# A change to a kernel

A Trainium2 kernel in Tile. Each change is traced through the code before it is run; then its result is given, and at the end why.

## The inputs

From the reference program:

~~~python
D_MODEL = 1024
BATCH = 1
SEQ = 2048
DEPTH = 1
DEC_BATCH = 1
DEC_SEQ = 2048
PAST_LEN = 128
HEAD_DIM = 64
A_HEADS = 8
A_KV_HEADS = 2
A_GROUP = A_HEADS // A_KV_HEADS
B_HEADS = 8
A_WIDTH = A_HEADS * HEAD_DIM
A_KV_WIDTH = A_KV_HEADS * HEAD_DIM
B_WIDTH = B_HEADS * HEAD_DIM
MIX_WIDTH = A_WIDTH + B_WIDTH
WINDOW = 128
A_BLOCK = 128
ROT_DIM = HEAD_DIM // 4
ROPE_THETA = 500000.0
GRID_W = 64
NA_ROWS_MAX = 8
NA_COLS = 16
NA_COL_BLOCK = 16
NA_KEY_COLS = 32
NA_N_COL_BLOCKS = GRID_W // NA_COL_BLOCK
PLE_DIM = 256
EPS = 1e-6
IN_WIDTHS = (A_WIDTH, A_KV_WIDTH, A_KV_WIDTH, A_WIDTH, B_WIDTH, B_WIDTH, B_WIDTH, B_WIDTH)
IN_WIDTH = sum(IN_WIDTHS)
IN_SPLITS = [int(v) for v in np.cumsum(IN_WIDTHS)[:-1]]
kernel_name = 'hymba_style_window_gqa_neighbourhood_encoder'
_drawn_inputs = setup_inputs
def setup_inputs(seed: int = 0) -> dict:
    key = jax.random.key(seed)
    ks = jax.random.split(key, 16)
    f32 = jnp.float32
    nrm = jax.random.normal
    return {
        'x_prompt': nrm(ks[0], (BATCH, SEQ, D_MODEL), f32),
        'x_sample': nrm(ks[1], (DEC_BATCH, DEC_SEQ, D_MODEL), f32),
        'p_prompt': nrm(ks[2], (DEPTH, BATCH, SEQ, PLE_DIM), f32),
        'p_sample': nrm(ks[3], (DEPTH, DEC_BATCH, DEC_SEQ, PLE_DIM), f32),
        'norm_w': 1.0 + 0.02 * nrm(ks[4], (DEPTH, D_MODEL), f32),
        'w_in': nrm(ks[5], (DEPTH, D_MODEL, IN_WIDTH), f32) * D_MODEL ** -0.5,
        'q_norm_a': 1.0 + 0.02 * nrm(ks[6], (DEPTH, HEAD_DIM), f32),
        'k_norm_a': 1.0 + 0.02 * nrm(ks[7], (DEPTH, HEAD_DIM), f32),
        'sink_a': 0.5 * nrm(ks[8], (DEPTH, A_HEADS), f32),
        'q_norm_b': 1.0 + 0.02 * nrm(ks[9], (DEPTH, HEAD_DIM), f32),
        'k_norm_b': 1.0 + 0.02 * nrm(ks[10], (DEPTH, HEAD_DIM), f32),
        'rpb_b': 0.1 * nrm(ks[11], (DEPTH, B_HEADS, 2 * NA_ROWS_MAX - 1, 2 * NA_COLS - 1), f32),
        'w_out': nrm(ks[12], (DEPTH, MIX_WIDTH, D_MODEL), f32) * MIX_WIDTH ** -0.5,
        'w_ple': nrm(ks[13], (DEPTH, PLE_DIM, D_MODEL), f32) * PLE_DIM ** -0.5,
        'w_ple_gate': nrm(ks[14], (DEPTH, D_MODEL, D_MODEL), f32) * D_MODEL ** -0.5,
    }
def setup_inputs(seed=0):
    import zlib
    import numpy as np
    out = dict(_drawn_inputs(seed))
    spreads = {}
    factors = {'norm_w': 8.0,
     'q_norm_a': 8.0,
     'k_norm_a': 8.0,
     'sink_a': 8.0,
     'q_norm_b': 8.0,
     'k_norm_b': 8.0,
     'rpb_b': 8.0,
     'p_prompt': 3.543,
     'p_sample': 3.551,
     'w_ple': 3.537,
     'w_ple_gate': 5.069}
    for name, (base, spread) in spreads.items():
        noise = np.random.default_rng([zlib.crc32(name.encode()), seed]).standard_normal(out[name].shape)
        drawn = base * np.exp(spread * noise) if base else spread * noise
        out[name] = jnp.asarray(drawn.astype(out[name].dtype))
    for name, factor in factors.items():
        out[name] = (out[name] * factor).astype(out[name].dtype)
    return out
~~~

## The kernel

This version passes the check below. Parts that the changes do not touch are left out, as marked.

~~~python
from contextlib import ExitStack
from functools import partial
from itertools import chain, islice
import numpy as np
import concourse.bass as bass
import concourse.tile as tile
from concourse import mybir
from concourse.masks import make_identity
F32 = mybir.dt.float32
F32R = mybir.dt.float32r
AF = mybir.ActivationFunctionType
ALU = mybir.AluOpType
AX = mybir.AxisListType
SEQ = 2048
DM = 1024
NT = SEQ // 128
KT = DM // 128
HD = 64
# ... lines 19 to 21 left out
COL_WIN = {0: (0, 24), 1: (8, 32), 2: (24, 32), 3: (40, 24)}
def window(b, cb):
    c0, nc_ = COL_WIN[cb]
    r0, wide, narrow = ROW_WIN[b]
    nr = wide if nc_ == 32 else narrow
    rows = 5 if nr == 15 else 4
    return r0, nr, c0, nc_, rows
# ... lines 29 to 32 left out
def query_rows(b, cb, j):
    r0, _, _, _, rows = window(b, cb)
    k0 = r0 + rows * j
    see = [r for r in range(8) if k0 - 7 <= min(max(8 * b + r - 4, 0), 24) <= k0 + rows - 1]
# ... lines 37 to 46 left out
PSB = {"pj": 3, "sc": 3, "ms": 2}
PSM = {"pt": "sc"}
SB = 5
KA = 33
PX = (14, 20)
PN = (6, 9)
PG = (3, 6)
PV = 21
PD = 9
PC = 6
PA = 4
PW = 13
PR = 14
PB = (26, 30)
TAIL = 8100
HOLD = {"wa": 20, "wb": 12, "wp": 0}
TW = 512
NU = SEQ // TW
AHEAD = 5
# ... lines 66 to 74 stand in the diff
    (0.00, 1, "sc", 0), (0.03, 1, "sc", 1), (0.07, 1, "sc", 2), (0.09, 0, "po", 2), (0.11, 1, "sc", 3), (0.16, 0, "po", 3),
    (0.16, 1, "exp", 0), (0.24, 0, "fin", 0), (0.35, 1, "prep", 0),
    (0.45, 1, "pt", 0), (0.52, 1, "pt", 1), (0.60, 1, "pt", 2), (0.66, 1, "po", 0), (0.74, 1, "pt", 3), (0.80, 1, "po", 1),
)
def emit(ctx, tc, io):
    nc = tc.nc
    dram = ctx.enter_context(tc.tile_pool(name="dram", bufs=1, space=bass.MemoryType.DRAM))
    cp = ctx.enter_context(tc.tile_pool(name="const", bufs=1))
    pp = ctx.enter_context(tc.tile_pool(name="psum", bufs=2, space=bass.MemoryType.PSUM))
    def ptile(shape, tag, name):
        tag = PSM.get(tag, tag)
        return pp.tile(shape, F32, tag=tag, name=name, bufs=PSB[tag])
    ident = cp.tile([128, 128], F32, tag="ident", name="ident")
    make_identity(nc, ident)
    rowwise = cp.tile([128, 128], F32, tag="rowwise", name="rowwise")
    nc.gpsimd.tensor_copy(rowwise.rearrange("p (r c) -> p r c", c=16), ident.rearrange("p (c r) -> p r c", r=8))
    nw = cp.tile([128, KT], F32, tag="nw", name="nw")
    nc.scalar.dma_start(nw, io["norm_w"])
    ms_a = cp.tile([128, 2 * NT], F32, tag="ms_a", name="ms_a")
    rs_b = cp.tile([128, 2 * NT], F32, tag="rs_b", name="rs_b")
    hr_b = cp.tile([128, 2 * NT], F32, tag="hr_b", name="hr_b")
# ... lines 96 to 99 left out
    nc.scalar.dma_start(wkt, io["qk_norms"])
# ... lines 101 to 105 left out
    main = ctx.enter_context(tc.tile_pool(name="main", bufs=1))
# ... lines 107 to 111 left out
    def rsqrt(v, y, n):
        nc.gpsimd.tensor_tensor(out=y, in0=v, in1=power.broadcast_to([128, n]), op=ALU.pow)
    copies = []
    def copied(src, rows, width):
        n = src.shape[1]
        d = dram.tile([rows, n], F32, tag=src.tensor.name + "_c", name=src.tensor.name + "_c")
        copies.extend((d[128 * j:128 * j + 128, c:c + width], src[128 * j:128 * j + 128, c:c + width])
                      for c in range(0, n, width) for j in range(rows // 128))
        return d
    def split_w(w, raw, sc, pin=lambda ins: ins):
        if sc is not None:
            pin(nc.scalar.activation(w[:, 0], raw, AF.Copy, scale=sc))
            pin(nc.vector.scalar_tensor_tensor(out=w[:, 1], in0=raw, scalar=sc, in1=w[:, 0].bitcast(F32),
                                               op0=ALU.mult, op1=ALU.subtract))
        else:
            pin(nc.scalar.copy(w[:, 0], raw))
            pin(nc.vector.tensor_tensor(out=w[:, 1], in0=raw, in1=w[:, 0].bitcast(F32), op=ALU.subtract))
# ... lines 129 to 140 left out
    def w_block(half, tag, j):
# ... lines 142 to 146 left out
        c0 = 1280 + 1024 * half + (512 if tag == "wb" else 0)
        return io["w_in"][128 * j:128 * j + 128, c0:c0 + 512]
    def load_w(half, tag):
        ws = []
        hold[0], step[0] = HOLD[tag], 4
        for j in range(KT):
# ... lines 153 to 155 left out
            else:
                raw = w[:, 1].bitcast(F32)
                nc.sync.dma_start(raw, plain_d[half, tag, j])
                jobs.append((f"{tag}{j}", partial(split_w, w, raw, nw[:, j:j + 1], P)))
            ws.append(w)
        return ws
    pre, due = [], []
    def presplit(load):
        if load:
# ... lines 165 to 167 left out
            if to_split:
# ... lines 169 to 171 left out
                due.append((to_split.pop(0), pre[0], 2 + pre[1] % 2))
                key, t, slot = due[0]
                nc.sync.dma_start(t[:, slot].bitcast(F32), w_block(*key))
        elif due:
            key, t, slot = due[0]
            raw, sc = t[:, slot].bitcast(F32), nw[:, key[2]:key[2] + 1]
            if key[0] in ("p", "o"):
                behind(nc.scalar.copy(t[:, 0], raw))
                behind(nc.vector.tensor_tensor(out=t[:, 1], in0=raw, in1=t[:, 0].bitcast(F32), op=ALU.subtract))
            else:
                behind(nc.scalar.activation(t[:, 0], raw, AF.Copy, scale=sc))
                behind(nc.vector.scalar_tensor_tensor(out=t[:, 1], in0=raw, scalar=sc, in1=t[:, 0].bitcast(F32),
                                                      op0=ALU.mult, op1=ALU.subtract))
# ... lines 185 to 188 left out
    def load_first(st, j, c, n):
        k = st.shape[1]
        nc.sync.dma_start(st[:, :, :n], io["w_in"][128 * j:128 * (j + k), c:c + n].rearrange("(j p) c -> p j c", p=128))
        return [st[:, i, :n] for i in range(k)]
    last_pe = []
    def pinned(ins):
        if last_pe:
            tc.add_manual_dep(ins.ins, last_pe.pop().name,
                              mybir.DependencyInfo(mybir.DependencyClass.NoSync, mybir.DependencyReason.DATA),
                              reason="tensor engine order")
        last_pe.append(ins.ins)
    def behind(ins):
        tc.add_manual_dep(ins.ins, last_pe[-1].name,
                          mybir.DependencyInfo(mybir.DependencyClass.NoSync, mybir.DependencyReason.DATA),
                          reason="behind the product")
    def mm(out, lhsT, rhs, start, stop):
        pinned(nc.tensor.matmul(out, lhsT, rhs, start=start, stop=stop))
    def tr(out, in_, eye=ident):
        pinned(nc.tensor.transpose(out, in_, eye))
    def project(ps, xr, w, cost):
        for k in range(KT):
# ... lines 210 to 223 stand in the diff
            yield
# ... lines 225 to 232 stand in the diff
            es = ap.tile([128, 4], F32, tag="es", name="es", bufs=3)
# ... lines 234 to 240 stand in the diff
        nc.gpsimd.tensor_tensor(out=g2, in0=gs.rearrange("p (h d) -> p h d", h=4),
                                in1=rd.unsqueeze(2).broadcast_to([128, 4, HD]), op=ALU.mult)
        sm["g2"] = g2.rearrange("p h d -> p (h d)")
        yield
    def split_q(pqt, q1, q2, part):
        a, z = 64 * part, 64 - 64 * part
        pin = P if part else lambda ins: ins
        pin(nc.scalar.copy(q1[part][a:a + 64], pqt[a:a + 64]))
        yield True
        pin(nc.vector.tensor_tensor(out=q2[part][a:a + 64], in0=pqt[a:a + 64], in1=q1[part][a:a + 64].bitcast(F32),
                                    op=ALU.subtract))
        nc.gpsimd.tensor_copy(q1[part][z:z + 64], q1[part][a:a + 64])
        yield True
    ab_stack = ctx.enter_context(ExitStack())
    ap = ab_stack.enter_context(tc.tile_pool(name="ab", bufs=1))
# ... lines 256 to 260 left out
    def load_block(key, tag, bufs):
        kind, f, i = key
        staged[key] = main.tile([128, 512], F32, tag=tag, name="st" + kind, bufs=bufs)
        if kind == "n":
            s, t = divmod(f, NT)
            src = io["x_n"][s][128 * t:128 * t + 128]
        else:
            src = io["x_a"][f] if f < 2 * NT else io["x_b"][f % (2 * NT)]
        nc.sync.dma_start(staged[key], src[:, 512 * i:512 * i + 512])
    def load_next():
        key = next(loads, None)
        if key is not None:
            load_block(key, "stage", 2)
    xt, stats = {}, {}
    def split(f, i, pin=lambda ins: ins, low=nc.gpsimd):
        if f >= 6 * NT:
            return
        if i == 0:
            xt[f] = main.tile([128, 2, KT, 128], F32R, tag="xr", name="xr", bufs=2)
        raw = staged.pop(("x", f, i)).rearrange("p (k t) -> p k t", k=4)
        hi, lo = (xt[f][:, a, 4 * i:4 * i + 4] for a in range(2))
        pin(nc.scalar.copy(hi, raw))
        low.tensor_tensor(out=lo, in0=raw, in1=hi.bitcast(F32), op=ALU.subtract)
        if f > 1:
            load_next()
    def square(f, i):
# ... lines 287 to 293 left out
        sqr = nc.scalar.activation(xn, xn, AF.Square, accum_out=ssq[:, 10 + i:11 + i])
# ... lines 295 to 303 left out
    warm = ap.tile([128, 512], F32R, tag="ot", name="warm", bufs=2)
    nc.vector.memset(warm.bitcast(F32), 0.0)
    ps = ptile([128, 512], "ms", "pwarm")
    for i in range(8):
        mm(ps, warm[:, :128], warm, True, True)
    wx = big([128, KT, 2, 256], F32R, "wx")
    w_q, w_g = ([main.tile([128, 2, 512], F32R, tag=f"{t}{j}", name=f"{t}{j}", bufs=1) for j in range(KT)]
                for t in ("wa", "wb"))
    st = [main.tile([128, 4, 256], F32, tag="p_t", name="ws", bufs=3) for _ in range(2)]
    raws_x, raws_q, raws_g = [], [], []
    for i in range(2):
        load_block(("x", 0, i), "stage", 2)
        raws_x += load_first(st[0][:, 2 * i:2 * i + 2], 2 * i, 0, 256)
    for i in range(2):
        raws_x += load_first(st[1][:, 2 * i:2 * i + 2], 4 + 2 * i, 0, 256)
    for i in range(2):
        load_block(("x", 1, i), "s", SB)
    raws_q += load_first(main.tile([128, 2, 512], F32, tag="p_t", name="ws", bufs=3), 0, 256, 512)
    raw = ap.tile([128, 4, 512], F32, tag="raw", name="ws", bufs=1)
    raws_q += load_first(raw[:, 0:2], 2, 256, 512)
    for i in range(2):
        load_block(("n", 0, i), "s", SB)
    raws_q += load_first(raw[:, 2:4], 4, 256, 512)
    cs = main.tile([128, 2, NT, 16], F32, tag="s", name="cs", bufs=SB)
    nc.sync.dma_start(cs, io["rope"])
    rw = ap.tile([128, 4, 16], F32, tag="rw", name="rw")
    nc.sync.dma_start(rw, io["rope_w"].partition_broadcast(128))
    for i in range(2):
        split(0, i, low=nc.vector)
# ... lines 333 to 340 left out
    raws_q += load_first(main.tile([128, 2, 512], F32, tag="p_t", name="ws", bufs=3), 6, 256, 512)
# ... lines 342 to 344 left out
        square(0, i)
    for i in range(2):
        square(1, i)
    blocks = [(half, tag, j) for half in range(2) for tag in ("wa", "wb") for j in range(KT)]
    parts_d = {(half, tag, j): dram.tile([128, 2, 512], F32, tag=f"sp_{half}{tag}{j}", name=f"sp_{half}{tag}{j}")
               for half, tag, j in blocks if half == 0 or tag == "wa" or j % 2 == 0}
    for half, tag, j in [("p", m, j) for m in range(2) for j in range(2)] + \
            [("o", name, j) for name in ("a11", "a12", "a22") for j in range(4)]:
        parts_d[half, tag, j] = dram.tile([128, 2, 512], F32, tag=f"sp_{half}{tag}{j}", name=f"sp_{half}{tag}{j}")
    to_split = list(parts_d)
    plain_d = {}
    for key in blocks:
        if key not in parts_d:
            plain_d[key] = dram.tile([128, 512], F32, tag="pl_%d%s%d" % key, name="pl_%d%s%d" % key)
            copies.append((plain_d[key], w_block(*key)))
# ... lines 360 to 366 stand in the diff
        nc.vector.tensor_tensor(out=tab[i // 2][:, i % 2], in0=cs[:, i % 2],
                                in1=rw[:, i].unsqueeze(1).broadcast_to([128, NT, 16]), op=ALU.mult)
    for j in (0, 2):
# ... lines 370 to 376 stand in the diff
    ks_a = big([128, 2, SEQ], F32R, "ks_a")
    vv = big([128, NT, 2, 2, HD], F32R, "vv")
    q2s = []
    for i in range(2):
        t = ap.tile([128, 2, 512], F32R, tag=f"q2{i}", name=f"q2{i}")
        nc.gpsimd.memset(t[64:128, 0].bitcast(F32), 0.0)
        nc.gpsimd.memset(t[0:64, 1].bitcast(F32), 0.0)
        q2s.append(t)
    ks_b, w_b, held = [], {}, {}
    v_d = {(half, s, cb): dram.tile([32, COL_WIN[cb][1], 4, 2, HD], F32, tag=f"v_d{half}{s}{cb}", name=f"v_d{half}{s}{cb}")
           for half in range(2) for s in range(2) for cb in range(4)}
    HS, HG, HN = {PX[0]: 0, PX[1]: 1}, {PG[0]: 0, PG[1]: 1}, {PN[0]: 0, PN[1]: 1}
    late = []
    last = {2 * NT - 2: 48, 4 * NT - 2: 24, 6 * NT - 2: 24}
    HX = {PB[0]: 0, PB[1]: 1}
    def keys_a(kt, t):
        pkt = ptile([128, 128], "ms", "pkt")
        tr(pkt, kt[:, 0:2, :].rearrange("p h d -> p (h d)"))
        c = slice(128 * t, 128 * t + 128)
        for e in range(2):
            a = 64 * e
            nc.scalar.activation(ks_a[a:a + 64, e, c], pkt[a:a + 64], AF.Copy, scale=wk[a:a + 64, 0:1])
        for e in range(2):
            a, z = 64 * e, 64 - 64 * e
            nc.vector.scalar_tensor_tensor(out=ks_a[z:z + 64, e, c], in0=pkt[a:a + 64], scalar=wk[a:a + 64, 0:1],
                                           in1=ks_a[a:a + 64, e, c].bitcast(F32), op0=ALU.mult, op1=ALU.subtract)
    def proj_a(f):
        s, t = divmod(f, NT)
        xr, ms, (ssq, ee) = xt.pop(f), ms_a[:, f:f + 1], stats.pop(f)
        ka = 22 if f in last else KA
        early = 1 < f < 2 * NT - 1
        pk = ptile([128, 256], "pj" if f > 1 else "sc", "pk")
# ... lines 409 to 412 left out
        P(nc.vector.tensor_scalar(out=ms, in0=ssq[:, 10:11], scalar1=ssq[:, 11:12], scalar2=1.0 / DM,
                                  op0=ALU.add, op1=ALU.mult))
        P(nc.vector.tensor_scalar(out=ee, in0=ms, scalar1=EPS, scalar2=EPS * EPS, op0=ALU.mult, op1=ALU.add))
        sq2 = ap.tile([128, 512], F32, tag="sq", name="sq2", bufs=2)
        nc.scalar.activation(sq2[:, :128], pk[:, 0:128], AF.Square)
        nc.vector.tensor_reduce(out=ssq[:, 8:10], in_=sq2[:, :128].rearrange("p (h d) -> p h d", d=HD),
                                op=ALU.add, axis=AX.X)
# ... lines 420 to 422 left out
        def values():
            P(nc.scalar.activation(vv[:, t, :, 0, :], pv, AF.Copy, scale=y[:, 10:11]))
            P(nc.vector.scalar_tensor_tensor(out=vv[:, t, :, 1, :], in0=pv, scalar=y[:, 10:11],
                                             in1=vv[:, t, :, 0, :].bitcast(F32), op0=ALU.mult, op1=ALU.subtract))
        def rope(v, n, tb):
            r = ap.tile([128, 2, 8, 16], F32, tag="vr_", name="r", bufs=2)
            cb_ = tab[tb][:, 0, t, :].unsqueeze(1).broadcast_to([128, n, 16])
            sb_ = tab[tb][:, 1, t, :].unsqueeze(1).broadcast_to([128, n, 16])
# ... lines 431 to 463 left out
        sq = ap.tile([128, 512], F32, tag="sq", name="sq", bufs=2)
# ... lines 465 to 475 left out
        pg = ptile([128, 512], "sc" if f == 1 else "pj", "pg")
# ... lines 477 to 490 left out
        gs = ap.tile([128, 512], F32, tag="qg", name="gs", bufs=6)
        nc.scalar.activation(gs, pg, AF.Tanh, scale=y[:, 11:12])
        def gate():
            P(nc.vector.scalar_tensor_tensor(out=gs, in0=gs, scalar=1.0, in1=pg, op0=ALU.add, op1=ALU.mult))
        if 1 < f < 2 * NT - 2:
            late.append(gate)
        else:
            gate()
        held[f] = q, gs, y
# ... lines 500 to 504 left out
    def combine():
        for i in range(2):
            for j in range(4):
                r = ap.tile([128, 2, 1024], F32, tag="raw", name="raw", bufs=1)
                w = io[("w_out", "w_gate")[i]]
# ... lines 510 to 513 left out
                for out, a, b, op in ((a22, a21, a22, ALU.add), (a21, a11, a21, ALU.subtract),
                                      (a11, a22, a11, ALU.subtract), (a12, a12, a11, ALU.subtract)):
# ... lines 516 to 521 left out
    def regroup(s):
        c = slice(NT * s, NT * s + NT)
        nc.sync.dma_start(ms_d[s * SEQ:(s + 1) * SEQ].rearrange("(t p) -> p t", p=128), ms_a[:, c])
        rows = ms_d.rearrange("(r k c) -> r k c", k=4, c=16)
        regroups.extend((ms_b[:, i:i + 1], rows[8 * (i // 4):8 * (i // 4) + 8, i % 4, :].rearrange("r c -> c r"))
                        for i in range(NT * s, NT * s + NT))
    regroups = []
    def regroup_next():
        for dst, src in regroups[:2]:
            P(nc.sync.dma_start(dst, src))
        del regroups[:2]
    def stats_b(s):
        c = slice(NT * s, NT * s + NT)
        tc.keep_in_program_order(nc.vector.tensor_scalar(out=ep_b[:, c], in0=ms_b[:, c], scalar1=EPS,
                                                         scalar2=EPS * EPS, op0=ALU.mult, op1=ALU.add))
        nc.vector.tensor_scalar(out=ms_b[:, c], in0=ms_b[:, c], scalar1=EPS, scalar2=None, op0=ALU.add)
        rsqrt(ms_b[:, c], rs_b[:, c], NT)
        nc.vector.tensor_scalar_mul(hr_b[:, c], rs_b[:, c], 0.5)
    qrest = {}
# ... lines 541 to 599 stand in the diff
        return {"sc": sc, "pt": pt, "po": po, "fin": fin, "prep": lambda _: nxt(f) if kv else None,
                "den": lambda _: next(got["ex"]), "rest": lambda _: None if kv else next(qrest[f])}
    pending = []
    def keys_b(kt, b, cb):
        pkt = ptile([128, 2, 16, 8], "ms", "pktb")
        for i in range(2):
            tr(pkt[:, i].rearrange("p c r -> p (c r)"), kt[:, 2 * i:2 * i + 2, :].rearrange("p h d -> p (h d)"))
        for e in range(2):
            a, z = 64 * e, 64 - 64 * e
            hi, lo = (ks_b[e][p:p + 64, 8 * b:8 * b + 8, :, 16 * cb:16 * cb + 16].rearrange("p r i c -> p i c r")
                      for p in (a, z))
            nc.scalar.copy(hi, pkt[a:a + 64])
            nc.vector.tensor_tensor(out=lo, in0=pkt[a:a + 64], in1=hi.bitcast(F32), op=ALU.subtract)
    def proj_b(f):
        half, st = divmod(f - 2 * NT, 2 * NT)
        s, j = divmod(st, NT)
        b, cb = divmod(j, 4)
# ... lines 617 to 620 left out
        w_qk, w_vg = w_b[half]
        xr = xt.pop(f)
        pk = ptile([128, 512], "pj", "pqk")
        for i, c in enumerate(project(pk, xr, lambda k, b: ready("wa", k, w_qk)[:, b, :], 215)):
            at = i + 24 if f in last else i
            if i == PD and f == 2 * NT + 9:
                stats_b(1)
            if at in HX:
                split(f + 1, HX[at])
# ... lines 630 to 632 left out
        sq = ap.tile([128, 512], F32, tag="sq", name="sqb", bufs=2)
        nc.scalar.activation(sq, pk, AF.Square)
        ssq = ap.tile([128, 8], F32, tag="ssq", name="ssqb", bufs=3)
        nc.vector.tensor_reduce(out=ssq, in_=sq.rearrange("p (h d) -> p h d", d=HD), op=ALU.add, axis=AX.X)
        vr = ap.tile([128, 8], F32, tag="vr", name="vrb", bufs=2)
        y = ap.tile([128, 8], F32, tag="y", name="yb", bufs=4)
        nc.vector.tensor_scalar(out=vr, in0=ssq, scalar1=1.0 / HD, scalar2=ep_b[:, st:st + 1],
                                op0=ALU.mult, op1=ALU.add)
# ... lines 641 to 643 left out
        def normed():
            for dst, c in ((kt, 4), (qg[:, 0], 0)):
                behind(nc.vector.tensor_tensor(out=dst, in0=pk[:, 64 * c:64 * c + 256].rearrange("p (h d) -> p h d", d=HD),
                                               in1=y[:, c:c + 4].unsqueeze(2).broadcast_to([128, 4, HD]), op=ALU.mult))
        yield 0, False
        pv = ptile([128, 512], "pj", "pvg")
        for i, c in enumerate(project(pv, xr, lambda k, b: ready("wb", k, w_vg)[:, b, :], 215)):
            if i + 24 in HX and f not in last:
# ... lines 652 to 662 left out
        v = ap.tile([128, 4, 2, HD], F32R, tag="sq", name="vb", bufs=2)
        vp = pv[:, 0:256].rearrange("p (h d) -> p h d", d=HD)
# ... lines 665 to 667 left out
        for w, (c0, ncol) in COL_WIN.items():
            lo, hi = max(c0, 16 * cb), min(c0 + ncol, 16 * cb + 16)
            if lo < hi:
                nc.sync.dma_start(v_d[half, s, w][8 * b:8 * b + 8, lo - c0:hi - c0].rearrange("r c h a d -> c r (h a d)"),
                                  v[8 * (lo - 16 * cb):8 * (hi - 16 * cb)].bitcast(F32).rearrange("p h a d -> p (h a d)"))
        gs = qg[:, 1].rearrange("p h d -> p (h d)")
        nc.scalar.activation(gs, pv[:, 256:512], AF.Tanh, scale=hr_b[:, st:st + 1])
        nc.vector.scalar_tensor_tensor(out=gs, in0=gs, scalar=1.0, in1=pv[:, 256:512], op0=ALU.add, op1=ALU.mult)
        held[f] = qg[:, 0], gs
        for _ in range(2 if f % 8 == 4 else 1):
            if next(combining, 0) == 0:
                combined.append(f)
        yield 0, False
    def prep_b(f):
        q = held[f][0]
        pqt = ptile([128, 256], "ms", "pqtb")
        for i in range(2):
            tr(pqt[:, 128 * i:128 * i + 128], q[:, 2 * i:2 * i + 2, :].rearrange("p h d -> p (h d)"))
        q1 = ap.tile([128, 2, 256], F32R, tag="q1", name="q1b", bufs=3)
        q1, q2 = [q1[:, e] for e in range(2)], [q2s[f % 2][:, e, :256] for e in range(2)]
        for e in range(2):
            a, z = 64 * e, 64 - 64 * e
            nc.scalar.activation(q1[e][a:a + 64], pqt[a:a + 64], AF.Copy, scale=wk[a:a + 64, 1:2])
            nc.vector.scalar_tensor_tensor(out=q2[e][a:a + 64], in0=pqt[a:a + 64], scalar=wk[a:a + 64, 1:2],
                                           in1=q1[e][a:a + 64].bitcast(F32), op0=ALU.mult, op1=ALU.subtract)
# ... lines 693 to 695 left out
    def unit_b(f):
        half, st = divmod(f - 2 * NT, 2 * NT)
        s, j = divmod(st, NT)
        b, cb = divmod(j, 4)
        _, gs = held[f]
        r0, nr, c0, ncol, rows = window(b, cb)
        kc, nch = rows * ncol, nr // rows
        n = nr * ncol
        if cb != 2:
            off, _ = BIAS_OFF[(row_type(b), col_type(cb))]
            if not bt:
                bt.append(big([128, 2, 4, 512], F32, "bias"))
            bt.append(bt[0][:, len(bt) % 2])
            nc.sync.dma_start(bt[-1][:, :, :n], io["bias"][half][:, off:off + 4 * n].rearrange("p (h n) -> p h n", h=4))
        bias = bt[-1]
        vw = [ap.tile([128, 4, 2 * HD], F32R, tag=("vp", "vr_")[j % 2], name="vw", bufs=3 - j % 2) for j in range(nch)]
        for j in range(nch):
            nc.sync.dma_start(vw[j][:kc].bitcast(F32).rearrange("p h d -> p (h d)"),
                              v_d[half, s, cb][r0 + rows * j:r0 + rows * j + rows]
                              .rearrange("r c h a d -> (r c) (h a d)"))
        sees = [query_rows(b, cb, j) for j in range(nch)]
        order = sorted(range(nch), key=lambda j: sees[j][1] - sees[j][0])
        at = [16 * sum(z - a for a, z in sees[:j]) for j in range(nch + 1)]
        sm, p_ts, got = sm_tiles(), [], {}
        def sc(h):
            ps = ptile([128, 512], "sc", "scb")
            for j, q in enumerate(qs[f]):
                mm(ps[:, :n].rearrange("p (r c) -> p r c", c=ncol), q[h % 2][:, 128 * (h // 2):128 * (h // 2) + 128],
# ... lines 724 to 730 stand in the diff
            pt = ptile([128, 512], "pt", "ptb")
            for j in order:
                c = at[j] - 16 * sees[j][0]
                tr(pt[:kc, c:c + 128], sm["s"][h][:, kc * j:kc * j + kc], rowwise)
            p_t = main.tile([128, 2, 512], F32R, tag="p_t", name="p_t", bufs=3)
            hi, lo, pf = p_t[:kc, 0, :at[-1]], p_t[:kc, 1, :at[-1]], pt[:kc, :at[-1]]
            nc.scalar.copy(hi, pf)
            nc.vector.tensor_tensor(out=lo, in0=pf, in1=hi.bitcast(F32), op=ALU.subtract)
            p_ts.append(p_t)
        def po(x):
            h = (0, 2, 1, 3)[x]
            e, i = h % 2, h // 2
            if i == 0:
                got["po"] = ptile([128, 2, 256], "ms", "pob")
            if x == 0:
                got["ot"] = ap.tile([128, 2, 2, 128], F32, tag="ot", name="otb", bufs=2)
            po, ot = got["po"], got["ot"]
            for j in order[::-1]:
                a, z = sees[j]
                mm(po[:, i, :].rearrange("p (a q) -> p a q", a=2)[:, :, 16 * a:16 * z], vw[j][:kc, h, :],
                   p_ts[x][:kc, :, at[j]:at[j + 1]], j == order[-1], j == order[0])
            if i == 1:
                a, z = 64 * e, 64 - 64 * e
                pq = po.rearrange("p i (a q) -> p i a q", a=2)
                nc.scalar.copy(ot[a:a + 64], pq[z:z + 64])
                nc.vector.tensor_tensor(out=ot[a:a + 64], in0=pq[a:a + 64], in1=ot[a:a + 64], op=ALU.add)
        def fin(_):
            pgt = ptile([128, 2, 128], "sc", "pgtb")
            for i in range(2):
                tr(pgt[:, i, :], sm["g2"][:, 128 * i:128 * i + 128], rowwise)
            o_t = ap.tile([128, 2, 128], F32, tag="o_t", name="o_tb", bufs=2)
            nc.gpsimd.tensor_tensor(out=o_t, in0=got["ot"][:, :, 0], in1=got["ot"][:, :, 1], op=ALU.add)
            nc.vector.tensor_tensor(out=o_t, in0=pgt, in1=o_t, op=ALU.mult)
            nc.sync.dma_start(ob_d[s][b, :, 2 * half:2 * half + 2, cb, :], o_t)
        return {"sc": sc, "pt": pt, "po": po, "fin": fin, "prep": lambda _: nxt(f), "exp": lambda _: next(got["ex"])}
    tiles = [(s, u) for s in range(2) for u in range(NU)]
    x1_d = [dram.tile([128, KT, TW], F32, tag=f"x1_d{n}", name=f"x1_d{n}") for n in range(len(tiles))]
    ple_d = [dram.tile([128, KT, TW], F32, tag=f"ple_d{n}", name=f"ple_d{n}") for n in range(len(tiles))]
    p_st, p_rs, early = {}, {}, {}
    def load_p(n):
        if n < len(tiles):
            s, u = tiles[n]
            p_st[n] = []
            for k in range(2):
                st = main.tile([128, TW], F32, tag="stage", name="p32", bufs=2)
                nc.sync.dma_start(st, io["p_t"][s][128 * k:128 * k + 128, TW * u:TW * u + TW])
                p_st[n].append(st)
    def split_p(n, later=False):
        t = p_rs[n] = main.tile([128, 2, 2, TW], F32R, tag="xr", name="p_r", bufs=2)
        def job(hi, lo, src):
            nc.scalar.copy(hi, src)
            nc.vector.tensor_tensor(out=lo, in0=src, in1=hi.bitcast(F32), op=ALU.subtract)
        for k, src in enumerate(p_st.pop(n)):
            todo = partial(job, t[:, k, 0], t[:, k, 1], src)
            if later:
                jobs.append((f"p{n}", todo))
            else:
                todo()
    def load_early(name):
# ... lines 790 to 795 left out
        for tag, key in keys:
            w = main.tile([128, 2, 512], F32R, tag=tag, name=tag, bufs=1)
            nc.sync.dma_start(w.bitcast(F32), parts_d[key])
            early[name].append(w)
    def ple_ahead(n, tail=False):
        load_p(n + 1)
        for m in range(KT):
            ps = ptile([128, TW], "pj", "pple")
            if m == 5 and n + 1 < len(tiles):
                split_p(n + 1)
            flush("p0")
            for k in range(2):
                w, c = early["p"][2 * (m // 4) + k], 128 * (m % 4)
                for i, (a, b) in enumerate(((0, 0), (0, 1), (1, 0))):
                    mm(ps, w[:, a, c:c + 128], p_rs[n][:, k, b], k == 0 and i == 0, k == 1 and i == 2)
                    yield 215
# ... lines 812 to 818 stand in the diff
    def nxt(f):
        if f + 1 < 6 * NT:
            qs[f + 1] = prep_a(f + 1) if f + 1 < 2 * NT else prep_b(f + 1)
    def filler(f):
        gen = proj_a(f) if f < 2 * NT else proj_b(f)
        for n, (cost, last_one) in enumerate(gen):
            if last_one:
                next(gen)
            elif hold[0] > 0:
                hold[0] -= 1
            elif n % step[0] == step[0] - 1:
                pump()
            yield cost
    def drain(gen, count=10 ** 9):
        for _ in range(count):
            if next(gen, None) is None:
                return
    first = [filler(0), filler(1)]
    for count, w, raws in ((24, (), ()), (24, w_q, raws_q), (10 ** 9, w_g, raws_g)):
        if w is w_q:
            for j in range(KT // 2, KT):
                split_w(w[j], raws[j], nw[:, j:j + 1])
            drain(first[0], 23)
            for j in range(KT):
                split_w(w_g[j], raws_g[j], nw[:, j:j + 1], P)
            drain(first[0], 1)
            drain(first[1], 24)
            continue
        for gen in first:
            if count > 24 and gen is first[1]:
# ... lines 849 to 851 left out
    def paired(f, n):
        a, b = filler(f), filler(f + 1)
        half, w = (f - 2 * NT) // (2 * NT) + 1, []
        yield from islice(a, n)
        yield from islice(b, n)
        if half < 2:
            w.append(load_w(half, "wa"))
# ... lines 859 to 862 left out
        if half == 2:
# ... lines 864 to 867 left out
        if half < 2:
            w.append(load_w(half, "wb"))
# ... lines 870 to 876 left out
    done = 2
    prev = None
    owed = 0
    for f in range(6 * NT):
# ... lines 881 to 888 left out
        for kv in range(2 if in_a else 1):
            unit = unit_a(f, kv) if in_a else unit_b(f)
            for part, now, act, i in PLAN_A if in_a else PLAN_B:
                at = (kv + part) / (2 if in_a else 1)
# ... lines 893 to 913 left out
    with tc.tile_pool(name="c", bufs=1, reuse_waits="tile") as op:
# ... lines 915 to 970 left out
        pair = []
        def piece(m, k):
# ... lines 973 to 975 left out
            at = (4 * m + k) % 8
            if at in (3, 5):
                pair.append(main.tile([128, 2, 2, TW], F32R, tag="xr", name="opd", bufs=2))
# ... lines 979 to 993 left out
        def product(m, mi):
# ... lines 995 to 1000 left out
            ps, c = acc[key], 128 * mi
# ... lines 1002 to 1023 left out
        def result(n, i, mi, ps):
            stage, g = groups[n]
            h, t = ((0, 0), (0, 0), (1, 0), (1, 1), (1, 1), (1, 0), (0, 1))[i]
            first, final = i not in (1, 4, 5), i not in (0, 2, 3)
# ... lines 1028 to 1041 left out
            if not first:
                P(V.tensor_tensor(out=r, in0=ps, in1=r, op=ALU.add))
# ... lines 1044 to 1046 left out
            P(nc.scalar.activation(r, ps if first else r, AF.Tanh, scale=0.5))
            behind_tanh()
            ends.append((r, 2 * g + t, 4 * h + mi))
        ends = []
        def behind_tanh():
            if ends:
                r, n, m = ends.pop()
                P(nc.vector.scalar_tensor_tensor(out=r, in0=r, scalar=1.0, in1=loaded.pop(0), op0=ALU.add, op1=ALU.mult))
                P(nc.vector.scalar_tensor_tensor(out=r, in0=r, scalar=0.5, in1=loaded.pop(0), op0=ALU.mult, op1=ALU.add))
                load_x()
                load_x()
                s, u = divmod(n, 4)
                P(nc.sync.dma_start(io["y_t"][s].rearrange("(m p) t -> p m t", p=128)[:, m, TW * u:TW * u + TW], r))
# ... lines 1060 to 1067 left out
        rest = ple_ahead(AHEAD + 2, True)
        drain(rest, 24)
        for k in range(4):
            piece(0, k)
        load_q(0, "s2")
        drain(rest)
# ... lines 1074 to 1077 left out
        for m in range(7 * len(groups)):
            n, i = divmod(m, 7)
            if i >= 3:
                load_raw(n + 1, i - 3)
            if n == 0:
                flush({2: "0s2", 3: "0s1", 4: "0s3", 6: "0s4"}.get(i))
            for mi in range(4):
                if (n == 0 and i in (1, 2, 3, 5)) or (n == n_o - 1 and i >= 3) or (n == n_o and i < 3):
                    pump()
                combos(n, i, mi)
                for k in range(2 * mi, 2 * mi + 2) if mi < 2 else ():
                    piece(m + 1, k)
                result(n, i, mi, product(m, mi))
            if n == n_o - 1:
                load_q(1, STEPS[i])
            elif n == n_o and i < 3:
# ... lines 1094 to 1101 stand in the diff
    ang = np.arange(SEQ, dtype=np.float32)[:, None] * inv[None, :]
    c, s = np.cos(ang).astype(np.float32), np.sin(ang).astype(np.float32)
    t = np.stack([np.concatenate([c, c], 1), np.concatenate([-s, s], 1)])
    return np.ascontiguousarray(t.reshape(2, NT, 128, 16).transpose(2, 0, 1, 3))
def _bias_index():
    parts = []
    qr, qc = np.arange(128) % 8, np.arange(128) // 8
    for b in (0, 1, 3):
        for cb in (0, 1, 3):
            r0, nr, c0, ncol, _ = window(b, cb)
            r, c = (8 * b + qr)[:, None], (16 * cb + qc)[:, None]
            kr = np.repeat(r0 + np.arange(nr), ncol)[None, :]
            kc = np.tile(c0 + np.arange(ncol), nr)[None, :]
            rs, cs = np.clip(r - 4, 0, 24), np.clip(c - 8, 0, 48)
            ok = (kr >= rs) & (kr < rs + 8) & (kc >= cs) & (kc < cs + 16)
            idx = np.clip(kr - r + 7, 0, 14) * 31 + np.clip(kc - c + 15, 0, 30)
            parts.append((idx, ok))
    return parts
def kernel(x_prompt, x_sample, p_prompt, p_sample, norm_w, w_in, q_norm_a, k_norm_a, sink_a,
# ... lines 1121 to 1123 left out
    f = lambda a: np.ascontiguousarray(np.asarray(a))
    xs = [f(x_prompt)[0], f(x_sample)[0]]
    w_in = f(w_in)[0]
    x_all = np.stack(xs)
    x_a = x_all.reshape(2, NT, 128, KT, 128).transpose(0, 1, 4, 3, 2).reshape(2 * NT, 128, DM)
    x_b = x_all.reshape(2, 4, 8, 4, 16, KT, 128).transpose(0, 1, 3, 6, 5, 4, 2).reshape(2 * NT, 128, DM)
    x_r = x_all.reshape(2 * NU, TW, KT, 128).transpose(0, 3, 2, 1)
    qcols = np.concatenate([np.arange(64) + 64 * h for h in (0, 4, 1, 5, 2, 6, 3, 7)])
    cols = [np.arange(512, 768), qcols, np.arange(768, 1280)]
    cols += [np.arange(256) + 1280 + 512 * i + 256 * h for h in range(2) for i in range(4)]
    w_in = w_in[:, np.concatenate(cols)]
    qa, ka, qb, kb = (f(a)[0] for a in (q_norm_a, k_norm_a, q_norm_b, k_norm_b))
    qk_norms = np.stack([np.concatenate([a, a]) for a in (qa, ka, qb, kb)], 1)
    sw = lambda a: np.concatenate([a[8:16], a[0:8]])
    rope_w = np.stack([qa[:16], sw(qa), ka[:16], sw(ka)])
    rpb = f(rpb_b)[0].reshape(8, 15 * 31)
    bias = []
    for half in range(2):
        cols = []
        for idx, ok in _bias_index():
            for h in range(4 * half, 4 * half + 4):
                cols.append(np.where(ok, rpb[h][idx], np.float32(NEG)))
        bias.append(np.concatenate(cols, 1))
    arrays = {
        "x_a": f(x_a), "x_b": f(x_b), "x_n": x_all, "x_r": f(x_r),
        "p_t": f(np.stack([f(p_prompt)[0, 0].T, f(p_sample)[0, 0].T])),
        "norm_w": f(f(norm_w)[0].reshape(KT, 128).T), "w_in": f(w_in),
        "qk_norms": f(qk_norms), "rope_w": f(rope_w), "sink": f(sink_a)[0], "bias": f(np.stack(bias)),
# ... lines 1152 to 1155 left out
    io = {n: nc.dram_tensor(n, a.shape, mybir.dt.from_np(a.dtype), kind="ExternalInput").ap() for n, a in arrays.items()}
    io["y_t"] = nc.dram_tensor("y_t", (2, DM, SEQ), F32, kind="ExternalOutput").ap()
# ... lines 1158 to 1162 left out
~~~

## The check

Each version is built for the chip and then run in the instruction-level simulator with its race detector on. The run must end, and the outputs must be finite and agree with the reference within bounds. A version can fail by a data race, a semaphore race, a deadlock, NaN or inf, wrong values, a read of memory that it has not written, or a refusal by the build. The simulator fills memory that was never written with NaN and refuses most reads of bytes that still belong to an earlier tile. Tile gives a tile its slot at its first write; tiles of one tag take their slots in the order in which the code first writes them, while other ready work may be reordered; a deadlock over slots is found when the kernel is built.

## Change 1, to the kernel above

~~~diff
--- before.py
+++ after.py
@@ -66,9 +66,9 @@
 CP = 2
 KB = 23
 PLAN_A = (
-    (0.04, 1, "sc", 0), (0.10, 1, "sc", 1), (0.12, 1, "sc", 2), (0.12, 1, "rest", 0), (0.14, 1, "sc", 3),
-    (0.14, 1, "rest", 1), (0.14, 0, "po", 0),
-    (0.22, 0, "po", 1), (0.34, 0, "po", 2), (0.36, 1, "den", 0), (0.45, 0, "fin", 0), (0.46, 1, "prep", 0),
+    (0.04, 1, "sc", 0), (0.10, 1, "sc", 1), (0.12, 1, "sc", 2), (0.12, 1, "rest", 0), (0.14, 0, "po", 0), (0.14, 1, "sc", 3),
+    (0.14, 1, "rest", 1),
+    (0.26, 0, "po", 1), (0.36, 1, "den", 0), (0.37, 0, "po", 2), (0.45, 0, "fin", 0), (0.46, 1, "prep", 0),
     (0.75, 1, "pt", 0), (0.79, 1, "pt", 1), (0.88, 1, "pt", 2),
 )
 PLAN_B = (
@@ -210,14 +210,16 @@
             for i, (a, b) in enumerate(((0, 0), (0, 1), (1, 0))):
                 mm(ps, xr[:, a, k, :], w(k, b), k == 0 and i == 0, k == KT - 1 and i == 2)
                 yield cost, k == KT - 1 and i == 2
-    def softmax(i, ps, n, bias, sm):
-        s = main.tile([128, 512], F32, tag="s", name="s", bufs=SB)
-        nc.vector.tensor_tensor_reduce(out=s[:, :n], in0=ps[:, :n], in1=bias, scale=1.0, scalar=-3.0e38,
-                                       op0=ALU.add, op1=ALU.max, accum_out=sm["mx"][:, i:i + 1])
+    def softmax(i, ps, n, bias, sm, s=None):
+        if s is None:
+            s = main.tile([128, 512], F32, tag="s", name="s", bufs=SB)[:, :n]
+        highest = nc.vector.tensor_tensor_reduce(out=s, in0=ps[:, :n], in1=bias, scale=1.0, scalar=-3.0e38,
+                                                 op0=ALU.add, op1=ALU.max, accum_out=sm["mx"][:, i:i + 1])
         sm["s"].append(s)
+        return highest
     def sm_tiles():
         return {"s": [], **{k: ap.tile([128, 4], F32, tag=k, name=k, bufs=3) for k in ("mx", "nm", "den", "rd")}}
-    def exps(sm, n, fct, gs, sink=None):
+    def exps(sm, fct, gs, sink=None):
         mx, nm, den, rd, ss = (sm[k] for k in ("mx", "nm", "den", "rd", "s"))
         if sink is None:
             nc.vector.tensor_scalar_mul(nm, mx, -1.0)
@@ -225,8 +227,7 @@
         else:
             nc.vector.scalar_tensor_tensor(out=nm, in0=mx, scalar=-1.0, in1=sink[1], op0=ALU.mult, op1=ALU.min)
         for n_, i in enumerate((0, 2, 1, 3) if sink is None else range(4)):
-            ex = nc.scalar.activation(ss[i][:, :n], ss[i][:, :n], AF.Exp, bias=nm[:, i:i + 1],
-                                      accum_out=den[:, i:i + 1])
+            ex = nc.scalar.activation(ss[i], ss[i], AF.Exp, bias=nm[:, i:i + 1], accum_out=den[:, i:i + 1])
             if sink is None and n_ == 0:
                 P(ex)
         if sink is not None:
@@ -234,7 +235,12 @@
             nc.vector.tensor_tensor(out=es, in0=sink[0], in1=nm, op=ALU.add)
             nc.scalar.activation(es, es, AF.Exp)
             yield
-            nc.vector.tensor_tensor(out=den, in0=den, in1=es, op=ALU.add)
+            for half in range(2):
+                for e in range(2):
+                    rows = slice(64 * e, 64 * e + 64)
+                    nc.vector.tensor_tensor(out=rd[64 * half:64 * half + 64, e::2], in0=den[rows, half::2],
+                                            in1=es[rows, half::2], op=ALU.add)
+            den = rd
         nc.vector.reciprocal(out=rd, in_=den)
         nc.vector.tensor_scalar_mul(rd, rd, fct)
         g2 = ap.tile([128, 4, HD], F32, tag="g2", name="g2", bufs=2)
@@ -360,7 +366,12 @@
     sums = [dram.tile([4, 128, 4, 512], F32, tag=f"sums{i}", name=f"sums{i}") for i in range(2)]
     w_gate_c = copied(io["w_gate"], DM, 1024)
     snk = ap.tile([128, 2, 8], F32, tag="snk", name="snk")
-    nc.sync.dma_start(snk[:, 0, :], io["sink"].partition_broadcast(128))
+    snk_all = ap.tile([128, 8], F32, tag="snk_all", name="snk_all")
+    nc.sync.dma_start(snk_all, io["sink"].partition_broadcast(128))
+    for e in range(2):
+        rows = slice(64 * e, 64 * e + 64)
+        nc.vector.tensor_copy(snk[rows, 0].rearrange("p (a b) -> p a b", b=2),
+                              snk_all[rows, e::2].unsqueeze(2).broadcast_to([64, 4, 2]))
     nc.vector.tensor_scalar_mul(snk[:, 1, :], snk[:, 0, :], -1.0)
     tab = [ap.tile([128, 2, NT, 16], F32, tag="vp", name=f"tab{i}", bufs=3) for i in range(2)]
     for i in range(4):
@@ -370,7 +381,7 @@
         raws_g += load_first(main.tile([128, 2, 512], F32, tag="p_t", name="ws", bufs=3), j, 768, 512)
     for j in range(4, KT):
         raws_g += load_first(ap.tile([128, 1, 512], F32, tag="qg", name="wg", bufs=6), j, 768, 512)
-    mask = ap.tile([128, 384], F32, tag="vp", name="mask", bufs=3)
+    mask = ap.tile([128, 320], F32, tag="vp", name="mask", bufs=3)
     nc.sync.dma_start(mask, io["band"])
     load_next()
     load_next()
@@ -541,59 +552,95 @@
     def prep_a(f):
         q = held[f][0]
         pqt = ptile([128, 512], "ms", "pqt")
+        halves = pqt.rearrange("p (r x e q) -> p r e x q", r=2, x=2, e=2)
         for i in range(4):
-            tr(pqt[:, 128 * i:128 * i + 128], q[:, 2 * i:2 * i + 2, :].rearrange("p h d -> p (h d)"))
+            tr(halves[:, i // 2, i % 2], q[:, 2 * i:2 * i + 2, :].rearrange("p h d -> p (h d)"),
+               ident.rearrange("p (x q) -> p x q", x=2))
         q1 = [ap.tile([128, 512], F32R, tag="q1", name="q1", bufs=3) for _ in range(2)]
         q2 = [q2s[f % 2][:, e] for e in range(2)]
         drain(split_q(pqt, q1, q2, 0))
         qrest[f] = split_q(pqt, q1, q2, 1)
         return q1, q2
+    seen = []
     def unit_a(f, kv):
         s, t = divmod(f, NT)
         _, gs, y = held[f]
-        k0, k1 = max(0, t - 1), min(NT, t + 2)
-        n = 128 * (k1 - k0)
-        m0 = 128 * (k0 - t + 1)
-        sm, prs, got = sm_tiles(), [], {}
+        left, right = t > 0, t < NT - 1
+        span = [(0 if left else 128 - 64 * half, 320 if right else 256 - 64 * half) for half in range(2)]
+        sm, pairs, prs, got = sm_tiles(), [], [], {}
         def sc(i):
+            pair, half = divmod(i, 2)
+            a, z = span[half]
+            c0, n = 128 * t - 128 + 64 * half, z - a
+            if half == 0:
+                pairs.append(ap.tile([128, 640], F32, tag="ev", name="s2", bufs=3))
+                if not right:
+                    nc.gpsimd.memset(pairs[pair][:, 256:320], 0.0)
             ps = ptile([128, 512], "sc", "sc")
             for j, q in enumerate(qs[f]):
-                mm(ps[:, :n], q[kv][:, 128 * i:128 * i + 128], ks_a[:, kv, 128 * k0:128 * k1], j == 0, j == 1)
-            softmax(i, ps, n, mask[:, m0:m0 + n], sm)
+                mm(ps[:, :n], q[kv][:, 128 * i:128 * i + 128], ks_a[:, kv, c0 + a:c0 + z], j == 0, j == 1)
+            seen[:] = softmax(i, ps, n, mask[:, a:z], sm, pairs[pair][:, 320 * half + a:320 * half + z]), i
             if i == 3:
-                got["ex"] = exps(sm, n, y[:, 11:12], gs[:, 256 * kv:256 * kv + 256],
+                got["ex"] = exps(sm, y[:, 11:12], gs[:, 256 * kv:256 * kv + 256],
                                  (snk[:, 0, 4 * kv:4 * kv + 4], snk[:, 1, 4 * kv:4 * kv + 4]))
                 next(got["ex"])
         def pt(j):
-            if j >= k1 - k0:
-                return
-            pt = ptile([128, 4, 128], "pt", "pt")
-            for i in range(4):
-                tr(pt[:, i, :], sm["s"][i][:, 128 * j:128 * j + 128])
+            pt = ptile([128, 512], "pt", "pt")
+            r, c = slice(0, 128), slice(0, 512)
+            if j == 0:
+                r, c = slice(0 if right else 64, 128 if left else 64), slice(0, 256)
+                for pair in range(2):
+                    tr(pt[:r.stop, 128 * pair:128 * pair + 128], pairs[pair][:, 256:256 + r.stop])
+            else:
+                if j == 1:
+                    c = slice(0 if left else 256, 512 if right else 256)
+                for x in range(c.start // 128, c.stop // 128):
+                    half, pair = divmod(x, 2)
+                    col = ((0, 512), (128, 384))[j - 1][half]
+                    tr(pt[:, 128 * x:128 * x + 128], pairs[pair][:, col:col + 128])
             pr = main.tile([128, 2, 512], F32R, tag="p_t", name="pr", bufs=3)
-            pf = pt.rearrange("p h q -> p (h q)")
-            nc.scalar.copy(pr[:, 0], pf)
-            nc.vector.tensor_tensor(out=pr[:, 1], in0=pf, in1=pr[:, 0].bitcast(F32), op=ALU.subtract)
+            nc.scalar.copy(pr[r, 0, c], pt[r, c])
+            nc.vector.tensor_tensor(out=pr[r, 1, c], in0=pt[r, c], in1=pr[r, 0, c].bitcast(F32), op=ALU.subtract)
             prs.append(pr)
+        def part(j, d, rows, cols, at, first=False, last=False, behind_max=False):
+            for i in range(2):
+                mm(got["po"][:, at:at + cols.stop - cols.start], vv[rows, t + d, kv].rearrange("p a d -> p (a d)"),
+                   prs[j][rows, i, cols], first and i == 0, last and i == 1)
+                if behind_max and i == 0:
+                    tc.add_manual_dep(last_pe[-1], seen[0].ins.name,
+                                      mybir.DependencyInfo(mybir.DependencyClass.Sync, mybir.DependencyReason.DATA),
+                                      reason="lower rows' products done")
         def po(j):
+            full, low, high = slice(0, 128), slice(0, 64), slice(64, 128)
+            first, second = slice(0, 256), slice(256, 512)
             if j == 0:
                 got["po"] = ptile([128, 512], "ms", "po")
-            if j < k1 - k0:
-                v = vv[:, k0 + j, kv].rearrange("p a d -> p (a d)")
-                for i in range(2):
-                    mm(got["po"], v, prs[j][:, i], j == 0 and i == 0, k0 + j == k1 - 1 and i == 1)
+                if right:
+                    part(0, 1, low, first, 0, True)
+                    part(1, 1, full, second, 256)
+                else:
+                    part(0, -1, high, first, 256, True)
+                if left:
+                    part(1, -1, full, first, 0)
+                got["order"] = seen[1:]
+            elif j == 1:
+                part(2, 0, full, slice(0, 512), 0, False, not (left and right))
+            elif left and right:
+                assert seen[1] == 3 and got["order"] == [2]
+                part(0, -1, high, first, 256, False, True, True)
         def fin(_):
             pgt = ptile([128, 2, 128], "sc", "pgt")
             for i in range(2):
                 tr(pgt[:, i, :], sm["g2"][:, 128 * i:128 * i + 128])
             ot = ap.tile([128, 2, 128], F32, tag="ot", name="ot", bufs=2)
-            ph2 = got["po"].rearrange("p (i e q) -> p e i q", e=2, q=128)
+            ph2 = got["po"].rearrange("p (x i e q) -> p e x i q", x=2, i=2, e=2)
+            oh = ot.rearrange("p i (x q) -> p x i q", x=2)
             for e in range(2):
                 a, z = 64 * e, 64 - 64 * e
-                nc.scalar.copy(ot[a:a + 64], ph2[z:z + 64, e])
+                nc.scalar.copy(oh[a:a + 64], ph2[z:z + 64, e])
             for e in range(2):
                 a = 64 * e
-                nc.vector.tensor_tensor(out=ot[a:a + 64], in0=ph2[a:a + 64, e], in1=ot[a:a + 64], op=ALU.add)
+                nc.vector.tensor_tensor(out=oh[a:a + 64], in0=ph2[a:a + 64, e], in1=oh[a:a + 64], op=ALU.add)
             nc.vector.tensor_tensor(out=ot, in0=pgt, in1=ot, op=ALU.mult)
             nc.sync.dma_start(oa_d[s].rearrange("(i p) q -> p i q", p=128)[:, 2 * kv:2 * kv + 2, 128 * t:128 * t + 128],
                               ot)
@@ -724,7 +771,7 @@
                    ks_b[h % 2][:, r0:r0 + nr, h // 2, c0:c0 + ncol], j == 0, j == 1)
             softmax(h, ps, n, bias[:, h, :n], sm)
             if h == 3:
-                got["ex"] = exps(sm, n, hr_b[:, st:st + 1], gs)
+                got["ex"] = exps(sm, hr_b[:, st:st + 1], gs)
                 next(got["ex"])
         def pt(x):
             h = (0, 2, 1, 3)[x]
@@ -812,7 +859,7 @@
             if tail:
                 ev = main.tile([128, TW], F32, tag="s", name="ev", bufs=SB)
             else:
-                ev = ap.tile([128, TW], F32, tag=("ev", "sq")[m // 2 % 2], name="ev", bufs=2)
+                ev = ap.tile([128, TW], F32, tag=("ev", "sq")[m // 2 % 2], name="ev", bufs=3 - m // 2 % 2)
             P(nc.scalar.copy(ev, ps))
             nc.sync.dma_start(ple_d[n][:, m], ev)
     qs = {}
@@ -1094,8 +1141,8 @@
                 flush("1" + STEPS[i + 4])
         behind_tanh()
 def _band():
-    q = np.arange(128)[:, None]
-    k = np.arange(384)[None, :]
+    q = np.arange(128)[:, None] % 64
+    k = np.arange(320)[None, :]
     return np.where((k >= q) & (k <= q + 256), 0.0, NEG).astype(np.float32)
 def _rope():
     inv = np.power(500000.0, -np.arange(0, 16, 2, dtype=np.float64) / 16).astype(np.float32)
~~~

### Trace

1. The hunks.
- PLAN_A: `po 0` moves ahead of `sc 3`; `po 1` goes to 0.26, `po 2` to 0.37.
- `softmax` takes an optional `s`; `exps` drops `n` and builds `rd` from `den`/`es` by four half-partition adds.
- `snk[:, 0]` is built from the new `snk_all`; `mask` and `_band` become 320 wide with `q % 64`.
- `prep_a` writes `pqt` through `halves`, a permuted view.
- `unit_a`: `pairs` [128,640] on tag "ev" (bufs 3); new `pt`, `part`, `po`, `fin`; PSUM tile `po` on tag "ms".
- `ple_ahead`: "ev" gets bufs 3, "sq" stays 2.

2. Layout of q. The `pqt` column is r*256 + x*128 + e*64 + q. Transpose i writes r = i//2, e = i%2, and both x. The slice `128*i` in `sc(i)` is therefore pair = i//2, half = i%2; partitions 0-63 hold head 2*pair and partitions 64-127 head 2*pair+1, for 64 queries. This matches `divmod(i, 2)`. Each output is two aligned runs of 64 fp32 in one bank, and `keys_b` already passes `tr` a rearranged output.

3. Mask. With c0 = 128t-128+64*half, column k is key c0+k and the query is 128t+64*half+q. The difference is k-q-128, so `k >= q` and `k <= q+256` give ±128. At t=0 the spans are (128,320) and (64,320), and c0+a = 0 for both. At t=15 they are (0,256) and (0,192), and c0+z = 1792+256 = 1856+192 = 2048. In bounds.

4. Sink. `snk[rows e, 0][a, b] = sink[2a+e]`. Column 4kv+i has a = 2kv + i//2, giving head 4kv + 2*pair + e, as step 2 requires. `snk_all` is written by its DMA first, and both row halves are written before `snk[:, 1]`.

5. `rd`. `rd[64*half + q, 2*pair+e] = den[64e+q, 2*pair+half] + es[...]` restores token-major order for `fct` and `gs`. The four adds cover all 128×4 elements. Can the shifted partitions be refused or hang? The Trainium skill, "VectorE: DVE Perf Modes", ties both to two SBUF inputs starting on different partitions. `den[rows]` and `es[rows]` start together; only the output moves.

6. Keys in `pairs`. Half 0 columns 0-127 are tile t-1, 128-255 tile t, and 256-319 the low keys of t+1. Half 1 sits at 320: 320-383 are the high keys of t-1, 384-511 tile t, and 512-639 tile t+1.
- `pt(0)` transposes 256:384, so rows low are t+1 for half 0 and rows high are t-1 for half 1.
- `pt(1)` uses columns 0 and 512; `pt(2)` uses 128 and 384. All agree with `part`.
- t=0: r = 0:64, reading 256:320 (written); `pt(1)` takes only x = 2,3, columns 512:640 (written, z=320).
- t=15: r = 64:128, and the transpose reads 256:384. Columns 256:320 are filled by `nc.gpsimd.memset(pairs[pair][:, 256:320], 0.0)`. `pt(1)` takes x = 0,1 only.
No unwritten read.

7. Written-bits of `po`, one bank. The Trainium skill, "PSUM — Partial Sum Buffer", says a start clears the bits of the whole bank on the written quadrants, and later matmuls overwrite where the bit is clear. Every output has 128 partitions.
- Middle t: the start writes 0:256; the first write to 256:512 overwrites; everything else adds. Half 0 gets t+1 low, t-1 and t; half 1 gets t+1, t and t-1 high.
- t=15: the start writes 256:512, `part(1,-1,...,0)` overwrites 0:256, and `po(1)` adds tile t.
- t=0: two parts plus `po(1)`.
The sums are complete, and `ph2` "(x i e q)" matches pr column half*256 + pair*128 + e*64 + q.

8. Row tiles in one bank. The same page says writes from different row tiles into one bank collide, and Tile gives two TensorE instructions queue order only. `part(0, 1, low, ...)` uses rows 0-63 and `part(0, -1, high, ...)` rows 64-127, both into `got["po"]`. For middle t, what keeps them apart? The first high matmul gets a Sync edge on `seen[0]`, the VectorE reduce of the latest `sc`.
- Plan order is sc 2, rest 0, po 0, sc 3. After `po(0)`, `seen[1:]` is [2]; at `po(2)`, `seen[1]` is 3, so the assert holds wherever a following unit runs its `sc` steps.
- `pinned` puts the sc 3 matmuls behind the low products. The Trainium skill, "TensorE: Matmul & The Clock Gate", states that matmuls start and end in program order. The reduce waits for the sc 3 matmuls, so the low products have ended when the high ones start.
- The last A unit, f=31, has t=15, so it skips the assert and uses high rows only. At t=0 only low rows are used.

9. The remaining neighbours: `part(0,1,low)` is followed at once by the full-row `part(1,1,full,second,256)` in the same bank, and at t=15 a high part is followed by a full one. The full tile occupies the same array rows as the half tile. The measured collision concerns different row tiles of one tiling mode; for half against full the Trainium skill does not say. This stays a residual risk.

10. Slots of "ev", bufs 3, two tiles per unit. Unit u's tiles are last read by `pt` at 0.75-0.88, before unit u+1's `sc 0`. Between 0.12 and 0.88 two slots are held, leaving one. `ple_ahead` tiles on "ev" are written by the ScalarE copy and released by their DMA, which waits on nothing later. A `pairs` write waits at most for earlier transposes, and no cycle forms. `3 - m // 2 % 2` gives 3 for "ev" and 2 for "sq", consistent with the other tiles of those tags. Whether further tiles use "ev" lies in left-out lines.

11. "p_t", bufs 3: `pt` now always makes three tiles, as middle tiles did before. They are read by `po 0-2` until 0.37 of the next unit, ahead of the next `pt` at 0.75. `prs[0]` now lives until `po 2`, still before that point. "ms", bufs 2: `po` is held from 0.14 to `fin` at 0.45, as before.

12. Space. "ev" grows from 2×2048 = 4096 to 3×2560 = 7680 bytes, +3584, plus 32 for `snk_all`. `mask` shrinks, but "vp" stays sized by `tab` at 2048 bytes. The total cannot be formed from the printed lines, so the fit is open.

13. B path: `softmax` stores `s[:, :n]`, and `pt` reads columns up to kc*nch = n. Behaviour is unchanged.

14. Weighing. No printed line yields a certain fault. The riskiest new access is the high-row matmul into the `po` bank after the low-row ones, closed by the `add_manual_dep(last_pe[-1], seen[0].ins.name, ...Sync...)` edge. What remains is possible only: the 3.5 KiB of growth or the 3-D `ident` operand at build, and the half/full adjacency of step 9. The version should pass.

Verdict before the run: it passes the check (chance of passing: 62 in 100).

### Result

The version passed the check. It also gave the right result on a Trainium2 chip.

## Why change 1 passed

A near version failed with a data race:

~~~text
PsumBankConflict: PSUM bank conflict (core 0): PE WRITE(po_1117) and the earlier PE WRITE(po_1117) both use PSUM bank 1, partitions 0-31, and nothing orders them: the earlier instruction is PE instruction #382 and engine PE is only synchronized with PE instructions through #359. PSUM collision: two Tensor Engine matmuls from different row tiles (stationary operands at SBUF partitions 0 and 64, tiling mode 64x128) write the same PSUM bank quadrant (partitions 0-127 and 0-127) without ordering. The PE array runs different row tiles of one tiling mode concurrently; on trn2 this is NRT error 1004 (PSUM_COLLISION) at 4 or more fp32 columns per matmul and silently wrong sums at 1-2 columns.
[cut]
~~~

From that version to this one:

~~~diff
--- before.py
+++ after.py
@@ -67,7 +67,7 @@
 KB = 23
 PLAN_A = (
-    (0.04, 1, "sc", 0), (0.10, 1, "sc", 1), (0.12, 1, "sc", 2), (0.12, 1, "rest", 0), (0.14, 1, "sc", 3),
-    (0.14, 1, "rest", 1), (0.14, 0, "po", 0),
-    (0.22, 0, "po", 1), (0.34, 0, "po", 2), (0.36, 1, "den", 0), (0.45, 0, "fin", 0), (0.46, 1, "prep", 0),
+    (0.04, 1, "sc", 0), (0.10, 1, "sc", 1), (0.12, 1, "sc", 2), (0.12, 1, "rest", 0), (0.14, 0, "po", 0), (0.14, 1, "sc", 3),
+    (0.14, 1, "rest", 1),
+    (0.26, 0, "po", 1), (0.36, 1, "den", 0), (0.37, 0, "po", 2), (0.45, 0, "fin", 0), (0.46, 1, "prep", 0),
     (0.75, 1, "pt", 0), (0.79, 1, "pt", 1), (0.88, 1, "pt", 2),
 )
@@ -214,7 +214,8 @@
         if s is None:
             s = main.tile([128, 512], F32, tag="s", name="s", bufs=SB)[:, :n]
-        nc.vector.tensor_tensor_reduce(out=s, in0=ps[:, :n], in1=bias, scale=1.0, scalar=-3.0e38,
-                                       op0=ALU.add, op1=ALU.max, accum_out=sm["mx"][:, i:i + 1])
+        highest = nc.vector.tensor_tensor_reduce(out=s, in0=ps[:, :n], in1=bias, scale=1.0, scalar=-3.0e38,
+                                                 op0=ALU.add, op1=ALU.max, accum_out=sm["mx"][:, i:i + 1])
         sm["s"].append(s)
+        return highest
     def sm_tiles():
         return {"s": [], **{k: ap.tile([128, 4], F32, tag=k, name=k, bufs=3) for k in ("mx", "nm", "den", "rd")}}
@@ -561,4 +562,5 @@
         qrest[f] = split_q(pqt, q1, q2, 1)
         return q1, q2
+    seen = []
     def unit_a(f, kv):
         s, t = divmod(f, NT)
@@ -578,5 +580,5 @@
             for j, q in enumerate(qs[f]):
                 mm(ps[:, :n], q[kv][:, 128 * i:128 * i + 128], ks_a[:, kv, c0 + a:c0 + z], j == 0, j == 1)
-            softmax(i, ps, n, mask[:, a:z], sm, pairs[pair][:, 320 * half + a:320 * half + z])
+            seen[:] = softmax(i, ps, n, mask[:, a:z], sm, pairs[pair][:, 320 * half + a:320 * half + z]), i
             if i == 3:
                 got["ex"] = exps(sm, y[:, 11:12], gs[:, 256 * kv:256 * kv + 256],
@@ -586,38 +588,45 @@
             pt = ptile([128, 512], "pt", "pt")
             r, c = slice(0, 128), slice(0, 512)
-            if j < 2:
+            if j == 0:
+                r, c = slice(0 if right else 64, 128 if left else 64), slice(0, 256)
+                for pair in range(2):
+                    tr(pt[:r.stop, 128 * pair:128 * pair + 128], pairs[pair][:, 256:256 + r.stop])
+            else:
                 if j == 1:
                     c = slice(0 if left else 256, 512 if right else 256)
                 for x in range(c.start // 128, c.stop // 128):
                     half, pair = divmod(x, 2)
-                    col = (128, 384)[half] if j == 0 else (0, 512)[half]
+                    col = ((0, 512), (128, 384))[j - 1][half]
                     tr(pt[:, 128 * x:128 * x + 128], pairs[pair][:, col:col + 128])
-            else:
-                r, c = slice(0 if right else 64, 128 if left else 64), slice(0, 256)
-                for pair in range(2):
-                    tr(pt[:r.stop, 128 * pair:128 * pair + 128], pairs[pair][:, 256:256 + r.stop])
             pr = main.tile([128, 2, 512], F32R, tag="p_t", name="pr", bufs=3)
             nc.scalar.copy(pr[r, 0, c], pt[r, c])
             nc.vector.tensor_tensor(out=pr[r, 1, c], in0=pt[r, c], in1=pr[r, 0, c].bitcast(F32), op=ALU.subtract)
             prs.append(pr)
+        def part(j, d, rows, cols, at, first=False, last=False, behind_max=False):
+            for i in range(2):
+                mm(got["po"][:, at:at + cols.stop - cols.start], vv[rows, t + d, kv].rearrange("p a d -> p (a d)"),
+                   prs[j][rows, i, cols], first and i == 0, last and i == 1)
+                if behind_max and i == 0:
+                    tc.add_manual_dep(last_pe[-1], seen[0].ins.name,
+                                      mybir.DependencyInfo(mybir.DependencyClass.Sync, mybir.DependencyReason.DATA),
+                                      reason="lower rows' products done")
         def po(j):
+            full, low, high = slice(0, 128), slice(0, 64), slice(64, 128)
+            first, second = slice(0, 256), slice(256, 512)
             if j == 0:
                 got["po"] = ptile([128, 512], "ms", "po")
-            def part(i, d, rows, cols, at):
-                mm(got["po"][:, at:at + cols.stop - cols.start], vv[rows, t + d, kv].rearrange("p a d -> p (a d)"),
-                   prs[j][rows, i, cols], j == 0 and i == 0, j == 2 and i == 1)
-            for i in range(2):
-                if j == 0:
-                    part(i, 0, slice(0, 128), slice(0, 512), 0)
-                elif j == 1:
-                    if left:
-                        part(i, -1, slice(0, 128), slice(0, 256), 0)
-                    if right:
-                        part(i, 1, slice(0, 128), slice(256, 512), 256)
+                if right:
+                    part(0, 1, low, first, 0, True)
+                    part(1, 1, full, second, 256)
                 else:
-                    if right:
-                        part(i, 1, slice(0, 64), slice(0, 256), 0)
-                    if left:
-                        part(i, -1, slice(64, 128), slice(0, 256), 256)
+                    part(0, -1, high, first, 256, True)
+                if left:
+                    part(1, -1, full, first, 0)
+                got["order"] = seen[1:]
+            elif j == 1:
+                part(2, 0, full, slice(0, 512), 0, False, not (left and right))
+            elif left and right:
+                assert seen[1] == 3 and got["order"] == [2]
+                part(0, -1, high, first, 256, False, True, True)
         def fin(_):
             pgt = ptile([128, 2, 128], "sc", "pgt")
~~~

The weak place is the PSUM tile `po`, one bank. On a middle tile it takes `part(0, 1, low, first, 0, True)`, with its stationary operand on partitions 0-63, and `part(0, -1, high, first, 256, False, True, True)`, on partitions 64-127.

The rule: matmuls from different row tiles of one tiling mode run concurrently and must not write the same bank quadrant unordered, even in disjoint columns. The message states it, and the Trainium skill, "PSUM — Partial Sum Buffer", agrees.

In the near version the last branch of `po` issued `slice(0, 64)` and `slice(64, 128)` parts back to back, joined by the NoSync edge of `pinned`, with no wait between them. The message names `po_1117` twice, partitions 0 and 64, mode 64x128; those two parts are the only matmuls into `po` whose stationary operand has 64 rows, so they are the pair. The kernel before the change used only full-row `vv[:, k0 + j, kv]`, a single row tile.

This version issues the low products in `po 0`, which PLAN_A now puts before `sc 3`, and the high ones in `po 2`. The first high matmul has a `Sync` edge on `seen[0]`, the VectorE reduce of `sc 3`. That reduce waits for score matmuls queued behind the low products, and matmuls end in program order. `assert seen[1] == 3 and got["order"] == [2]` guards this order at build. Edge tiles use one half only.

The trace in hindsight. Step 8 decided it: it found the two row tiles in `po` and followed the chain from the low products through the `sc 3` matmuls and their reduce to the Sync edge. The result settles two open doubts: the 3584 + 32 bytes of step 12 and the 3-D `ident` operand both built. On step 9, the message limits the conflict to one tiling mode, and the chip run was right with half and full rows adjacent. Steps 10 and 12 rested on left-out lines and said so; step 8 assumed that the loop, whose body is left out, runs PLAN_A in listed order.

To carry over. When a change splits a matmul's contraction into partition halves that write one PSUM bank quadrant, check that a real semaphore chain or an explicit drain, not TensorE queue order alone, lies between the low-row and high-row matmuls. Where the chain borrows another engine's instruction, confirm that its producer matmuls are issued after the first half.
